# A change to a kernel

A Trainium2 kernel in raw Bass. Each change is traced through the code before it is run; then its result is given, and at the end why.

## The inputs

From the reference program:

~~~python
D_MODEL = 1024
BATCH = 1
SEQ = 256
DEPTH = 2
GRID_W = 64
CTX_LEN = 256
HEAD_DIM = 64
ATTN_DIM = D_MODEL // 2
N_Q_HEADS = ATTN_DIM // HEAD_DIM
N_KV_HEADS = N_Q_HEADS // 4
Q_PER_KV = N_Q_HEADS // N_KV_HEADS
KV_DIM = N_KV_HEADS * HEAD_DIM
GMLP_DIM = D_MODEL - ATTN_DIM
GMLP_GROUP_DIM = 128
N_GMLP_GROUPS = GMLP_DIM // GMLP_GROUP_DIM
CHUNK = 128
MIX_DIM = ATTN_DIM + GMLP_DIM
IN_DIM = ATTN_DIM + 2 * KV_DIM + 2 * GMLP_DIM
FF_DIM = 4 * D_MODEL
Q_BLOCK = 128
ROPE_THETA = 10000.0
EPS = 1e-6
N_MOD = 6
N_DIFF_HEADS = 4
DIFF_V_DIM = 2 * HEAD_DIM
DIFF_QK = N_DIFF_HEADS * 2 * HEAD_DIM
DIFF_WIDTH = N_DIFF_HEADS * DIFF_V_DIM
N_FOX_HEADS = 8
FOX_WIDTH = N_FOX_HEADS * HEAD_DIM
N_BUCKETS = 32
MAX_DISTANCE = 128
N_KEYS = 128
N_EXPERTS = N_KEYS * N_KEYS
PEER_HEADS = 8
PEER_TOPK = 16
PEER_QDIM = 256
PEER_HALF = PEER_QDIM // 2
TOKEN_BLOCK = 128
IN_SIZES = (DIFF_QK, DIFF_QK, DIFF_WIDTH, FOX_WIDTH, FOX_WIDTH, FOX_WIDTH, N_FOX_HEADS, D_MODEL, D_MODEL)
def setup_inputs(seed=0):
    out = dict(first_inputs(seed))
    for name, value in second_inputs(seed + 1).items():
        if name != "x":
            out[name + "_2"] = value
    return out
def setup_inputs(seed=0):
    import zlib
    import numpy as np
    out = dict(_drawn_inputs(seed))
    spreads = {}
    factors = {'norm1_g': 4.072,
     'q_norm_g': 8.0,
     'k_norm_g': 8.0,
     'gmlp_norm_g': 6.82,
     'b_spatial': 6.988,
     'norm2_g': 2.834,
     'norm1_g_2': 7.261,
     'b_forget_2': 8.0,
     'diff_lambda_2': 8.0,
     'diff_subln_g_2': 52.488,
     'norm2_g_2': 59.383,
     'final_norm_g_2': 8.412}
    for name, (base, spread) in spreads.items():
        noise = np.random.default_rng([zlib.crc32(name.encode()), seed]).standard_normal(out[name].shape)
        drawn = base * np.exp(spread * noise) if base else spread * noise
        out[name] = __import__('jax').numpy.asarray(drawn.astype(out[name].dtype))
    for name, factor in factors.items():
        out[name] = (out[name] * factor).astype(out[name].dtype)
    return out
~~~

## The kernel

This version passes the check below. Parts that the changes do not touch are left out, as marked.

~~~python
import math
from contextlib import ExitStack
import numpy as np
import concourse.bass as bass
from concourse import mybir
F32 = mybir.dt.float32
U32 = mybir.dt.uint32
ALU = mybir.AluOpType
ACT = mybir.ActivationFunctionType
AX = mybir.AxisListType
P = 128
D = 1024
KD = D // P
LAYERS = 2
LAT = 2
TILES = 4
SEQ = LAT * P
HD = 64
AH, AKV = 8, 2
QW, KVW, GW = 512, 128, 512
ZW = QW + 2 * KVW
FF = 4 * D
EPS = 1e-6
CH = 512
SLOTS = 4
SCALE = HD ** -0.5
DH, FH = 4, 8
W2IN = 5128
FFCOL = 3072
PH, TOPK, NK = 8, 16, 128
NE = NK * NK
CONSTS = 13
CHUNKS_A, CHUNKS_B = 68, 18
PICKS = PH * TOPK
ROWS = 16
HALF = ROWS // 2
NEG = -1.0e30
REL = 384
def t5_bucket(dist, buckets=32, far=128):
    n = np.maximum(dist, 0)
    exact = buckets // 2
    nf = np.maximum(n, 1).astype(np.float32)
    large = exact + (np.log(nf / np.float32(exact)) / np.float32(math.log(far / exact))
                     * np.float32(buckets - exact)).astype(np.int32)
    return np.where(n < exact, n, np.minimum(large, buckets - 1))
# ... lines 46 to 55 left out
    onehot = np.zeros((33, REL), np.float32)
    onehot[t5_bucket(dist), np.arange(REL)] = dist >= 0
    onehot[32] = np.where(dist >= 0, 0.0, NEG)
# ... lines 59 to 61 left out
    pickv = np.zeros((2, 2, P), np.float32)
    pickv[np.arange(2), np.arange(2)] = 1.0
# ... lines 64 to 70 left out
def build(nc, A, out):
    ctx = ExitStack()
    with ctx:
        ctx.enter_context(nc.allow_non_contiguous_dma("small strided loads"))
        def sb(name, shape, dt=F32):
            return ctx.enter_context(nc.sbuf_tensor(name, shape, dt))
        def sem(name):
            return ctx.enter_context(nc.semaphore(name))
        def spread(ap, axis, n):
            ap = ap.unsqueeze(axis)
            shape = list(ap.shape)
            shape[axis] = n
            return ap.broadcast_to(shape)
        ring = sb("ring", [P, SLOTS, KD * CH])
        x = sb("x", [P, TILES, D])
        hT = sb("hT", [P, KD, TILES * P])
        big = sb("big", [P, 16384])
        gate = sb("gate", [P, 2, 2, D])
        xn = sb("xn", [P, 2, D])
        kT = sb("kT", [P, 2, TILES * P])
        wide = sb("wide", [P, D])
        ggain = sb("ggain", [P, GW])
        wsp = sb("wsp", [P, 4, P])
        wsT = sb("wsT", [P, 4, P])
        eye = sb("eye", [P, P])
        rows = sb("rows", [72, P])
        cols = sb("cols", [P, 72])
        cond = sb("cond", [P, 16])
        pickv = sb("pickv", [2, 2, P])
        rope = sb("rope", [P, LAT, 2, HD])
        modcol = sb("modcol", [P, 4, KD, 2])
        modA = sb("modA", [P, 2, KD, 2])
# ... lines 103 to 113 left out
        rel = sb("rel", [33, DH])
# ... lines 115 to 119 left out
        pick_now = sb("pick_now", [P, 2, HALF], U32)
        bias_rows = nc.dram_tensor("bias_rows", [DH, P, REL], F32).ap()
        h1T = big[:, :].rearrange("p (b t) -> p b t", t=TILES * P)
        modrow = big[0:2, 0:6 * D]
        bmod = big[0:2, 6 * D:12 * D]
        z = big[:, 0:3072].rearrange("p (t n) -> p t n", t=TILES)
        ug = big[:, 3072:7168].rearrange("p (a t n) -> p a t n", a=2, t=TILES)
        gm = big[:, 7168:9216].rearrange("p (t n) -> p t n", t=TILES)
# ... lines 128 to 131 left out
        tB = big[:, 14976:15616]
        qn = big[:, 15616:16384]
        gq = wide[:, 0:640]
        onehot = kT[0:33, 0, 0:REL]
        brow = kT[0:DH, 1, 0:REL]
        dfT = big[:, 0:4096].rearrange("p (a b t) -> p a b t", a=4, b=4)
        dfv = big[:, 4096:6144].rearrange("p (a t n) -> p a t n", a=2, t=LAT)
        sig = big[:, 6144:10240].rearrange("p (a b t) -> p a b t", a=2, b=KD)
# ... lines 140 to 174 left out
        bank = [ctx.enter_context(nc.psum_tensor(f"bank{i}", [P, 512], F32)) for i in range(8)]
        FIRST = ["col", "rel", "mod", "modT", "gate", "xTv", "xTs", "z", "ws", "qkT", "sp", "s",
                 "pT", "o", "mT", "y", "f1", "f2"]
        SECOND = {"BxTv": 4, "BxTs": 4, "proj": 36, "ff": 1, "sk": 1, "Bs": 32, "BpT": 24, "Bo": 4,
                  "yT": 4, "mg": 8, "By": 4, "q2": 16, "sc": 8, "acc": 2}
        filled = {f: sem("filled_" + f) for f in FIRST + list(SECOND)}
        emptied = {f: sem("emptied_" + f) for f in FIRST + list(SECOND)}
        landed = [sem(f"chunk_landed{i}") for i in range(SLOTS)]
        chunk_used = sem("chunk_used")
        consts_in, x_in, bmod_in, wide_in = sem("consts_in"), sem("x_in"), sem("bmod_in"), sem("wide_in")
        bias_out, bias_in, final_in = sem("bias_out"), sem("bias_in"), sem("final_in")
        modA_ready = sem("modA_ready")
        xn_ready, qn_ready, vn_ready = sem("xn_ready"), sem("qn_ready"), sem("vn_ready")
        nm_ready, pv_done, mix_ready = sem("nm_ready"), sem("pv_done"), sem("mix_ready")
        layer_done = sem("layer_done")
        result_ready, out_done = sem("result_ready"), sem("out_done")
        row_in = [sem(f"row_in{i}") for i in range(ROWS)]
        VROWS = [j for j in range(ROWS) if j % 4 == 3]
        PROWS = [j for j in range(ROWS) if j % 4 != 3]
        NV, NP, RUN = len(VROWS), len(PROWS), PICKS // ROWS
        PER = {"Bxn": 4, "ff_z": 1, "ff_e": 1, "c_ready": 1, "p_ready": 32, "w_ready": 8,
# ... lines 196 to 200 left out
        S = {f: sem(f) for f in PER}
# ... lines 202 to 204 left out
        class Side:
            def __init__(self):
                self.layer, self.n, self.held = None, {}, [None] * 8
            def at(self, n, name):
                return n if self.layer is None else self.layer * PER[name] + n
            def next(self, fam):
                self.n[fam] = self.n.get(fam, 0) + 1
                return self.at(self.n[fam], fam)
            def freed(self, b):
                if self.held[b] is None:
                    return (consts_in, 16 * CONSTS) if self.layer is None else (layer_done, self.layer + 1)
                old, n = self.held[b]
                return emptied[old], self.at(n, old)
            def claim(self, fam, b):
                self.n[fam] = self.n.get(fam, 0) + 1
                self.held[b] = (fam, self.n[fam])
                return bank[b]
            def new_layer(self, layer):
                self.layer, self.n, self.held = layer, {}, [None] * 8
        GROUPS, n = [], 0
        for kind, heads, maps in ((0, DH, 2), (1, FH, 1)):
# ... lines 226 to 228 left out
                    n += maps
        GROUP_OF = [g for g, (kind, *_) in enumerate(GROUPS) for _ in range(2 - kind)]
        LAST_GROUP = [3, 7, 15, 23]
        @block.sync
        def _(sp):
            count = 0
            def put(src, slot):
                k, w = src.shape[1], src.shape[2]
                dst = ring[:, slot, 0:k * w].rearrange("p (k n) -> p k n", k=k)
                sp.dma_start(dst, src).then_inc(landed[slot], 16)
            def chunk(src):
                nonlocal count
                if count >= SLOTS:
                    sp.wait_ge(chunk_used, count - SLOTS + 1)
                put(src, count % SLOTS)
                count += 1
            for layer in range(LAYERS):
                w = A["w_mod"][layer].rearrange("(k p) n -> p k n", p=P)
                for c in range(12):
                    chunk(w[:, :, c * CH:(c + 1) * CH])
                w = A["w_in"][layer].rearrange("(k p) n -> p k n", p=P)
                for a, b in ((0, 512), (512, 768), (768, 1280), (1280, 1792)):
                    chunk(w[:, :, a:b])
                w = A["w_out"][layer].rearrange("(k p) n -> p k n", p=P)
                for c in range(2):
                    chunk(w[:, :, c * CH:(c + 1) * CH])
                w = A["w_ff1"][layer].rearrange("(k p) n -> p k n", p=P)
                for c in range(8):
                    chunk(w[:, :, c * CH:(c + 1) * CH])
                w = A["w_ff2"][layer].rearrange("(c k p) n -> c p k n", p=P, k=KD)
                for h in range(2):
                    for c in range(4):
                        chunk(w[c, :, :, h * CH:(h + 1) * CH])
            assert count == CHUNKS_A
            with sp.Fori(0, LAYERS) as l:
                c = 0
                def chunk_of_layer(src):
                    nonlocal c
                    sp.wait_ge(chunk_used, l * CHUNKS_B + CHUNKS_A + max(0, c - SLOTS + 1))
                    sp.nop(nofuse=True)
                    put(src, c % SLOTS)
                    c += 1
                def of_layer(name):
                    w = A[name].rearrange("l (k p) n -> l p k n", p=P)
                    return w[bass.ds(l, 1)].rearrange("l p k n -> (l p) k n")
                w = of_layer("w_in_2")
                for a in (0, 512, 1024, 1536, 2048, 2560, 3080, 3592, 4104, 4616):
                    chunk_of_layer(w[:, :, a:a + CH])
                chunk_of_layer(of_layer("w_diff_o_2"))
                chunk_of_layer(of_layer("w_fox_o_2"))
                for name, m in (("w_out_2", 2), ("w_query_2", 4)):
                    w = of_layer(name)
                    for i in range(m):
                        chunk_of_layer(w[:, :, i * CH:(i + 1) * CH])
                assert c == CHUNKS_B
            sp.wait_ge(result_ready, 1)
            sp.dma_start(out.rearrange("o (t p) n -> (o p) t n", p=P), xn[:, :, :]).then_inc(out_done, 16)
            sp.wait_ge(out_done, 16)
        @block.gpsimd
        def _(pool):
            me = Side()
            def load(dst, src, s):
                pool.dma_start(dst, src).then_inc(s, 16)
            load(eye[:, :], A["eye"], consts_in)
            load(rows[0:8, :], A["c"].rearrange("a (k p) -> (a k) p", p=P), consts_in)
            load(rows[8:16, :], A["c_ctx"].rearrange("(k p) -> k p", p=P), consts_in)
            for i, name in enumerate(("norm1_g", "norm2_g", "norm1_g_2")):
                load(rows[16 + 16 * i:32 + 16 * i, :], A[name].rearrange("l (k p) -> (l k) p", p=P), consts_in)
            load(rows[64:72, :], A["b_spatial"].rearrange("l g p -> (l g) p"), consts_in)
            load(onehot, A["onehot"], consts_in)
            load(rel[0:32, :], A["rel_bias_2"], consts_in)
            load(rel[32:33, :], A["ones4"], consts_in)
            load(pickv[:, :, :], A["pickv"].rearrange("a (b p) -> a b p", b=2), consts_in)
            load(rope[:, :, :, :], A["rope"].rearrange("(t p) (a n) -> p t a n", p=P, a=2), consts_in)
            load(iota[:, :], A["iota16"].broadcast_to([P, 16]), consts_in)
            load(x[:, 0:2, :], A["x"].rearrange("o (t p) n -> (o p) t n", p=P), x_in)
            load(x[:, 2:4, :], A["ctx"].rearrange("o (t p) n -> (o p) t n", p=P), x_in)
            for layer in range(LAYERS):
                if layer:
                    pool.wait_ge(filled["f2"], 2 * TILES)
                load(bmod, A["b_mod"][layer:layer + 1, :].broadcast_to([2, 6 * D]), bmod_in)
                for a in range(AH + AKV):
                    g = A["q_norm_g" if a < AH else "k_norm_g"][layer:layer + 1]
                    load(gq[:, a * HD:(a + 1) * HD], g.broadcast_to([P, HD]), wide_in)
                load(ggain[:, :], A["gmlp_norm_g"][layer:layer + 1].broadcast_to([P, GW]), wide_in)
                load(wsp[:, :, :], A["w_spatial"][layer].rearrange("g p q -> p g q"), wide_in)
                if layer == 0:
                    pool.wait_ge(emptied["rel"], 1)
                    load(bias_rows, spread(brow, 1, P), bias_out)
            pool.wait_ge(bias_out, 16)
            pool.wait_ge(layer_done, 1)
            load(bias, bass.AP(tensor=bias_rows.tensor, offset=P - 1, ap=[[REL - 1, P], [P * REL, DH], [1, SEQ]]), bias_in)
            load(mask, A["mask"], bias_in)
# ... lines 322 to 326 left out
                def of_layer(name):
                    return A[name][bass.ds(l, 1)]
# ... lines 329 to 372 left out
        def _(pe):
            me = Side()
            chunks = 0
            def next_chunk():
                nonlocal chunks
                slot, n = chunks % SLOTS, chunks // SLOTS + 1
                if me.layer is None:
                    pe.wait_ge(landed[slot], 16 * n)
                else:
                    before = len(range(slot, CHUNKS_A, SLOTS))
                    pe.wait_ge(landed[slot], me.at(16 * (n + before), f"landed{slot}"))
                chunks += 1
                return slot
            def fill(fam, ins):
                ins.then_inc(filled[fam], 1)
            read = 0
            def used(m=1):
                nonlocal read
                read += m
            def tell(ins):
                nonlocal read
                if read:
                    ins.then_inc(chunk_used, read)
                    read = 0
            def norm_T(fams, source, ready, tiles, name=None, first=0):
                for t in range(tiles):
                    pe.wait_ge(ready, me.at(first + t + 1, name))
                    for half, fam in enumerate(fams):
                        pe.wait_ge(*me.freed((2 * t + half) % 8))
                        o = me.claim(fam, (2 * t + half) % 8)
                        for b in range(4):
                            k = 4 * half + b
                            last = nc.tensor.transpose(o[:, b * P:(b + 1) * P], source(t)[:, k * P:(k + 1) * P], eye[:, :])
                            if b == 0:
                                tell(last)
                        fill(fam, last)
            def product(o, lhs, rhs):
                n = len(lhs)
                last = None
                for k in range(n):
                    last = nc.tensor.matmul(o, lhs[k], rhs[k], start=k == 0, stop=k == n - 1)
                    if k == 0 and n == KD:
                        tell(last)
                return last
            pe.wait_ge(consts_in, 16 * CONSTS)
            pe.wait_ge(*me.freed(0))
            fill("col", nc.tensor.transpose(me.claim("col", 0)[:, 0:72], rows[:, :], eye[0:72, 0:72]))
            pe.wait_ge(*me.freed(1))
            fill("rel", nc.tensor.matmul(me.claim("rel", 1)[0:DH, 0:REL], rel[:, :], onehot, start=True, stop=True))
            pe.wait_ge(emptied["col"], me.at(1, "col"))
            units, tiles_before = 0, 0
            for layer in range(LAYERS):
                NT = TILES if layer == 0 else LAT
                for c in range(12):
                    slot = next_chunk()
                    pe.wait_ge(*me.freed(c % 8))
                    o = me.claim("mod", c % 8)
                    last = product(o[0:2, :], [cond[:, k::KD] for k in range(KD)],
                                   [ring[:, slot, k * CH:(k + 1) * CH] for k in range(KD)])
                    fill("mod", last)
                    used()
                pe.wait_ge(emptied["mod"], me.at(me.n["mod"], "mod"))
                pe.wait_ge(*me.freed(4))
                o = me.claim("modT", 4)
                for i, kind in enumerate((0, 1, 3, 4)):
                    for k in range(KD):
                        at = (i * KD + k) * 2
                        last = nc.tensor.transpose(o[:, at:at + 2], modrow[:, kind * D + k * P:kind * D + (k + 1) * P],
                                                   eye[0:2, 0:2])
                        if at == 0:
                            tell(last)
                fill("modT", last)
                b = 5
                for g, kind in enumerate((2, 5)):
                    for v in range(2 if layer == 0 else 1):
                        for half in range(2):
                            pe.wait_ge(*me.freed(b % 8))
                            o = me.claim("gate", b % 8)
                            at = kind * D + half * CH
                            fill("gate", nc.tensor.matmul(o[:, :], pickv[:, v, :], modrow[:, at:at + CH],
                                                          start=True, stop=True))
                            b += 1
                norm_T(("xTv", "xTs"), lambda t: xn[:, t % 2, :], xn_ready, TILES, first=tiles_before)
# ... lines 456 to 459 left out
                for c in range(4):
                    slot, w = next_chunk(), (512, 256, 512, 512)[c]
                    for t in range(TILES if c == 1 else NT):
                        pe.wait_ge(*me.freed(b % 8))
                        o = me.claim("z", b % 8)
                        last = product(o[:, 0:w], [hT[:, k, t * P:(t + 1) * P] for k in range(KD)],
# ... lines 466 to 500 left out
                N = NT * AH
# ... lines 502 to 541 left out
                for half in range(2):
                    slot = next_chunk()
                    for t in range(NT):
                        pe.wait_ge(*me.freed((half * NT + t) % 8))
                        o = me.claim("y", (half * NT + t) % 8)
                        last = product(o[:, :], [hT[:, k, t * P:(t + 1) * P] for k in range(KD)],
# ... lines 548 to 554 left out
                for c in range(8):
                    slot = next_chunk()
                    for i in range(4):
                        pe.wait_ge(*me.freed((c * 4 + i) % 8))
                        o = me.claim("f1", (c * 4 + i) % 8)
                        last = product(o[:, 0:NT * P],
                                       [ring[:, slot, k * CH + i * P:k * CH + (i + 1) * P] for k in range(KD)],
                                       [hT[:, k, 0:NT * P] for k in range(KD)])
                        fill("f1", last)
                    used()
                for half in range(2):
                    outs = []
                    for t in range(NT):
                        pe.wait_ge(*me.freed(half * NT + t))
                        outs.append(me.claim("f2", half * NT + t))
                    for c in range(4):
                        slot = next_chunk()
                        if half == 0:
                            pe.wait_ge(emptied["f1"], me.at(me.n["f1"] - 32 + 8 * (c + 1), "f1"))
                        for t in range(NT):
                            for k in range(KD):
# ... lines 576 to 580 left out
                            if c == 3:
                                fill("f2", last)
                        used()
            tell(pe.drain())
            with pe.Fori(0, LAYERS) as l:
                me.new_layer(l)
                chunks = 0
# ... lines 588 to 591 left out
                b = 4
                def columns(fam, slot, block, w=CH):
                    nonlocal b
                    pe.wait_ge(*me.freed(b % 8))
                    o = me.claim(fam, b % 8)
                    last = product(o[:, 0:SEQ], [ring[:, slot, k * w + block * P:k * w + (block + 1) * P] for k in range(KD)],
                                   [h2[:, k, :] for k in range(KD)])
                    fill(fam, last)
                    b += 1
                    return last
# ... lines 602 to 749 left out
        def _(act):
            me = Side()
            def free(fam, ins):
                ins.then_inc(emptied[fam], 1)
            act.wait_ge(filled["col"], me.next("col"))
            nc.scalar.activation(cols[:, :], bank[0][:, 0:72], ACT.Copy)
            free("col", nc.scalar.activation(cond[:, :], bank[0][:, 0:16], ACT.Silu))
            act.wait_ge(filled["rel"], me.next("rel"))
            free("rel", nc.scalar.activation(brow, bank[1][0:DH, 0:REL], ACT.Copy))
            units = 0
            for layer in range(LAYERS):
                NT = TILES if layer == 0 else LAT
                b = 5
                for g in range(2):
                    for v in range(2 if layer == 0 else 1):
                        for half in range(2):
                            act.wait_ge(filled["gate"], me.next("gate"))
                            free("gate", nc.scalar.activation(gate[:, g, v, half * CH:(half + 1) * CH],
                                                              bank[b % 8][:, :], ACT.Copy))
                            b += 1
                def norm_evac(which, tiles):
                    act.wait_ge(modA_ready, layer + 1)
                    for t in range(tiles):
                        act.wait_ge(filled["xTs"], me.next("xTs"))
                        for i in range(4):
                            k = 4 + i
                            last = nc.scalar.activation(hT[:, k, t * P:(t + 1) * P],
                                                        bank[(2 * t + 1) % 8][:, i * P:(i + 1) * P], ACT.Identity,
                                                        bias=modcol[:, 2 * which, k, t // 2:t // 2 + 1],
                                                        scale=modA[:, which, k, t // 2:t // 2 + 1])
                        free("xTs", last)
                norm_evac(0, TILES)
                b = 0
                for c in range(4):
                    for t in range(TILES if c == 1 else NT):
# ... lines 785 to 793 left out
                act.wait_ge(filled["ws"], me.next("ws"))
                free("ws", nc.scalar.activation(wsT[:, :, :].rearrange("p g n -> p (g n)"), bank[b % 8][:, :], ACT.Copy))
                b += 1
                if layer == 0:
                    act.wait_ge(bias_out, 16)
                for t in range(TILES):
                    if t < NT:
                        act.wait_ge(filled["qkT"], me.next("qkT"))
# ... lines 802 to 809 left out
                N = NT * AH
# ... lines 811 to 924 left out
        def _(dve):
            me = Side()
            v = nc.vector
            def flush():
                return dve.drain()
            def free(fam, ins):
                ins.then_inc(emptied[fam], 1)
            def rstd(o, i, n):
                w = i.shape[1]
                m, y, a, b = (nw[:, k, 0:w] for k in range(4))
                v.tensor_scalar(m, i, 1.0 / n, EPS, ALU.mult, ALU.add)
                flush()
                v.tensor_single_scalar(a.bitcast(U32), m.bitcast(U32), 1, ALU.logical_shift_right)
                flush()
                v.tensor_scalar(y.bitcast(U32), a.bitcast(U32), -1.0, float(0x5F3759DF), ALU.mult, ALU.add)
                flush()
                for step in range(3):
                    v.tensor_tensor(a, y, y, ALU.mult)
                    flush()
                    v.scalar_tensor_tensor(b, a, -0.5, m, ALU.mult, ALU.mult)
                    flush()
                    v.scalar_tensor_tensor(y if step < 2 else o, b, 1.5, y, ALU.add, ALU.mult)
                    flush()
            def row_stats(tiles):
                for t in range(tiles):
                    v.tensor_tensor_reduce(out=xn[:, t % 2, :], in0=x[:, t, :], in1=x[:, t, :], scale=1.0,
                                           scalar=0.0, op0=ALU.mult, op1=ALU.add, accum_out=ss[:, t:t + 1])
                    if t % 2:
                        flush()
                rstd(rst[:, 0:tiles], ss[:, 0:tiles], D)
            def row_norm(t, o):
                return v.tensor_scalar(o, x[:, t, :], rst[:, t:t + 1], None, ALU.mult)
            dve.wait_ge(emptied["col"], me.at(1, "col"))
            dve.wait_ge(x_in, 32)
            v.memset(st[:, :], 1.0)
            flush()
            transposed, units = 0, 0
            for layer in range(LAYERS):
                NT = TILES if layer == 0 else LAT
                dve.wait_ge(bmod_in, 16 * (layer + 1))
                for c in range(12):
                    dve.wait_ge(filled["mod"], me.next("mod"))
                    at = slice(c * CH, (c + 1) * CH)
                    free("mod", v.tensor_tensor(modrow[:, at], bank[c % 8][0:2, :], bmod[:, at], ALU.add))
                dve.wait_ge(filled["modT"], me.next("modT"))
                free("modT", v.tensor_copy(modcol[:, :, :, :].rearrange("p a k v -> p (a k v)"), bank[4][:, 0:64]))
                flush()
                for which in range(2):
                    g = cols[:, 16 + 16 * which + 8 * layer:24 + 16 * which + 8 * layer]
                    v.scalar_tensor_tensor(modA[:, which, :, :], modcol[:, 2 * which + 1, :, :], 1.0,
                                           spread(g, 2, 2), ALU.add, ALU.mult)
                flush().then_inc(modA_ready, 1)
                def norm(which, tiles):
                    nonlocal transposed
                    if transposed:
                        dve.wait_ge(filled["xTs"], transposed)
                    row_stats(tiles)
                    for t in range(tiles + 1):
                        if t < tiles:
                            if transposed + t - 2 >= 0:
                                dve.wait_ge(filled["xTs"], transposed + t - 1)
                            row_norm(t, xn[:, t % 2, :]).then_inc(xn_ready, 1)
                        if t >= 1:
                            dve.wait_ge(filled["xTv"], me.next("xTv"))
                            u = t - 1
                            for i in range(4):
                                last = v.tensor_scalar(hT[:, i, u * P:(u + 1) * P], bank[2 * u % 8][:, i * P:(i + 1) * P],
                                                       modA[:, which, i, u // 2:u // 2 + 1],
                                                       modcol[:, 2 * which, i, u // 2:u // 2 + 1], ALU.mult, ALU.add)
                            free("xTv", last)
                    transposed += tiles
# ... lines 996 to 998 left out
                def heads(ap, t):
                    return ap[:, (0 if t < NT else AH) * HD:(AH + AKV) * HD].rearrange("p (h n) -> p h n", n=HD)
                def head_stats(t):
                    return st[:, t * 10 + (0 if t < NT else AH):t * 10 + 10]
# ... lines 1003 to 1071 left out
                N = NT * AH
                def attn_out(t):
                    w = rs[:, t * AH:(t + 1) * AH]
                    dve.wait_ge(pv_done, units + (t + 1) * AH)
                    v.reciprocal(rr[:, :], w)
                    flush()
                    free("o", v.tensor_tensor(z[:, t, 0:512].rearrange("p (h n) -> p h n", n=HD),
                                              bank[6 + t % 2][:, :].rearrange("p (h n) -> p h n", n=HD),
                                              spread(rr[:, :], 2, HD), ALU.mult))
                    flush().then_inc(mix_ready, 1)
# ... lines 1082 to 1093 left out
                def gated(fam, which, at, banks):
                    for half in range(2):
                        for t in range(NT):
                            dve.wait_ge(filled[fam], me.next(fam))
                            cut = slice(half * CH, (half + 1) * CH)
                            tmp = xn[:, t % 2, 0:CH]
                            free(fam, v.tensor_tensor(tmp, bank[banks(half, t)][:, :], gate[:, which, t // 2, cut], ALU.mult))
                            flush()
                            v.tensor_tensor(x[:, t, cut], x[:, t, cut], tmp, ALU.add)
                            flush()
                gated("y", 0, 0, lambda half, t: (half * NT + t) % 8)
                norm(1, NT)
                for c in range(32):
                    dve.wait_ge(filled["f1"], me.next("f1"))
                    s = bank[c % 8][:, 0:NT * P]
                    v.tensor_scalar(xn[:, c % 2, 0:NT * P], s, 0.0, None, ALU.max)
                    flush()
                    free("f1", v.tensor_tensor(h1T[:, c, 0:NT * P], s, xn[:, c % 2, 0:NT * P], ALU.mult))
                gated("f2", 1, 0, lambda half, t: half * NT + t)
            v.memset(layerE[:, :], 0.0)
            flush().then_inc(layer_done, 1)
            dve.wait_ge(bias_in, 32)
            with dve.Fori(0, LAYERS) as l:
# ... lines 1117 to 1120 left out
                for t in range(LAT):
                    row_norm(t, xn[:, t, :]).then_inc(S["Bxn"], 1)
                for t in range(LAT):
                    dve.wait_ge(filled["BxTv"], me.next("BxTv"))
# ... lines 1125 to 1338 left out
def used():
    raise NotImplementedError
_INS = ["x", "c", "ctx", "c_ctx", "w_mod", "b_mod", "norm1_g", "w_in", "q_norm_g", "k_norm_g",
# ... lines 1342 to 1345 left out
def kernel(**inputs):
# ... lines 1347 to 1351 left out
    for name, a in {**named, **constants()}.items():
        arrays[f"in_{name}"] = a
        views[name] = nc.dram_tensor(f"in_{name}", a.shape, mybir.dt.from_np(a.dtype), kind="ExternalInput").ap()
    out = nc.dram_tensor("out_x", (1, SEQ, D), F32, kind="ExternalOutput").ap()
# ... lines 1356 to 1359 left out
~~~

## The check

Each version is built for the chip and then run in the instruction-level simulator with its race detector on. The run must end, and the outputs must be finite and agree with the reference within bounds. A version can fail by a data race, a semaphore race, a deadlock, NaN or inf, wrong values, a read of memory that it has not written, or a refusal by the build. The simulator fills memory that was never written with NaN and refuses most reads of bytes that still belong to an earlier tile.

## Change 1, to the kernel above

~~~diff
--- before.py
+++ after.py
@@ -29,7 +29,7 @@
 FFCOL = 3072
 PH, TOPK, NK = 8, 16, 128
 NE = NK * NK
-CONSTS = 13
+VECTORS, CONSTS = 7, 9
 CHUNKS_A, CHUNKS_B = 68, 18
 PICKS = PH * TOPK
 ROWS = 16
@@ -95,8 +95,8 @@
         eye = sb("eye", [P, P])
         rows = sb("rows", [72, P])
         cols = sb("cols", [P, 72])
-        cond = sb("cond", [P, 16])
-        pickv = sb("pickv", [2, 2, P])
+        cond = sb("cond", [P, KD, 32])
+        pickv = sb("pickv", [P, 2, P])
         rope = sb("rope", [P, LAT, 2, HD])
         modcol = sb("modcol", [P, 4, KD, 2])
         modA = sb("modA", [P, 2, KD, 2])
@@ -120,8 +120,9 @@
         pick_now = sb("pick_now", [P, 2, HALF], U32)
         bias_rows = nc.dram_tensor("bias_rows", [DH, P, REL], F32).ap()
         h1T = big[:, :].rearrange("p (b t) -> p b t", t=TILES * P)
-        modrow = big[0:2, 0:6 * D]
-        bmod = big[0:2, 6 * D:12 * D]
+        modrow = [kT[:, 0, :], kT[:, 1, :], wsT[:, :, :].rearrange("p g n -> p (g n)")]
+        bmod = [wide[:, 0:CH], wide[:, CH:2 * CH], ggain[:, :]]
+        modt = xn[:, :, CH:2 * CH]
         z = big[:, 0:3072].rearrange("p (t n) -> p t n", t=TILES)
         ug = big[:, 3072:7168].rearrange("p (a t n) -> p a t n", a=2, t=TILES)
         gm = big[:, 7168:9216].rearrange("p (t n) -> p t n", t=TILES)
@@ -132,8 +133,8 @@
         tB = big[:, 14976:15616]
         qn = big[:, 15616:16384]
         gq = wide[:, 0:640]
-        onehot = kT[0:33, 0, 0:REL]
-        brow = kT[0:DH, 1, 0:REL]
+        onehot = hT[0:33, 4, 0:REL]
+        brow = hT[0:DH, 5, 0:REL]
         dfT = big[:, 0:4096].rearrange("p (a b t) -> p a b t", a=4, b=4)
         dfv = big[:, 4096:6144].rearrange("p (a t n) -> p a t n", a=2, t=LAT)
         sig = big[:, 6144:10240].rearrange("p (a b t) -> p a b t", a=2, b=KD)
@@ -181,9 +182,9 @@
         emptied = {f: sem("emptied_" + f) for f in FIRST + list(SECOND)}
         landed = [sem(f"chunk_landed{i}") for i in range(SLOTS)]
         chunk_used = sem("chunk_used")
-        consts_in, x_in, bmod_in, wide_in = sem("consts_in"), sem("x_in"), sem("bmod_in"), sem("wide_in")
+        vectors_in, consts_in, x_in, bmod_in, wide_in = sem("vectors_in"), sem("consts_in"), sem("x_in"), sem("bmod_in"), sem("wide_in")
         bias_out, bias_in, final_in = sem("bias_out"), sem("bias_in"), sem("final_in")
-        modA_ready = sem("modA_ready")
+        cond_zero, modA_ready = sem("cond_zero"), sem("modA_ready")
         xn_ready, qn_ready, vn_ready = sem("xn_ready"), sem("qn_ready"), sem("vn_ready")
         nm_ready, pv_done, mix_ready = sem("nm_ready"), sem("pv_done"), sem("mix_ready")
         layer_done = sem("layer_done")
@@ -242,10 +243,11 @@
                     sp.wait_ge(chunk_used, count - SLOTS + 1)
                 put(src, count % SLOTS)
                 count += 1
+            def mod_chunk(layer, c):
+                chunk(A["w_mod"][layer].rearrange("(k p) n -> p k n", p=P)[:, :, c * CH:(c + 1) * CH])
+            for c in range(12):
+                mod_chunk(0, c)
             for layer in range(LAYERS):
-                w = A["w_mod"][layer].rearrange("(k p) n -> p k n", p=P)
-                for c in range(12):
-                    chunk(w[:, :, c * CH:(c + 1) * CH])
                 w = A["w_in"][layer].rearrange("(k p) n -> p k n", p=P)
                 for a, b in ((0, 512), (512, 768), (768, 1280), (1280, 1792)):
                     chunk(w[:, :, a:b])
@@ -255,10 +257,14 @@
                 w = A["w_ff1"][layer].rearrange("(k p) n -> p k n", p=P)
                 for c in range(8):
                     chunk(w[:, :, c * CH:(c + 1) * CH])
+                    if layer == 0:
+                        mod_chunk(1, c)
                 w = A["w_ff2"][layer].rearrange("(c k p) n -> c p k n", p=P, k=KD)
                 for h in range(2):
                     for c in range(4):
                         chunk(w[c, :, :, h * CH:(h + 1) * CH])
+                        if layer == 0 and h == 0:
+                            mod_chunk(1, 8 + c)
             assert count == CHUNKS_A
             with sp.Fori(0, LAYERS) as l:
                 c = 0
@@ -289,24 +295,21 @@
             me = Side()
             def load(dst, src, s):
                 pool.dma_start(dst, src).then_inc(s, 16)
-            load(eye[:, :], A["eye"], consts_in)
-            load(rows[0:8, :], A["c"].rearrange("a (k p) -> (a k) p", p=P), consts_in)
-            load(rows[8:16, :], A["c_ctx"].rearrange("(k p) -> k p", p=P), consts_in)
-            for i, name in enumerate(("norm1_g", "norm2_g", "norm1_g_2")):
-                load(rows[16 + 16 * i:32 + 16 * i, :], A[name].rearrange("l (k p) -> (l k) p", p=P), consts_in)
-            load(rows[64:72, :], A["b_spatial"].rearrange("l g p -> (l g) p"), consts_in)
             load(onehot, A["onehot"], consts_in)
             load(rel[0:32, :], A["rel_bias_2"], consts_in)
             load(rel[32:33, :], A["ones4"], consts_in)
-            load(pickv[:, :, :], A["pickv"].rearrange("a (b p) -> a b p", b=2), consts_in)
+            for q in range(4):
+                load(pickv[32 * q:32 * q + 2, :, :], A["pickv"].rearrange("a (b p) -> a b p", b=2), consts_in)
             load(rope[:, :, :, :], A["rope"].rearrange("(t p) (a n) -> p t a n", p=P, a=2), consts_in)
             load(iota[:, :], A["iota16"].broadcast_to([P, 16]), consts_in)
-            load(x[:, 0:2, :], A["x"].rearrange("o (t p) n -> (o p) t n", p=P), x_in)
-            load(x[:, 2:4, :], A["ctx"].rearrange("o (t p) n -> (o p) t n", p=P), x_in)
             for layer in range(LAYERS):
                 if layer:
-                    pool.wait_ge(filled["f2"], 2 * TILES)
-                load(bmod, A["b_mod"][layer:layer + 1, :].broadcast_to([2, 6 * D]), bmod_in)
+                    pool.wait_ge(emptied["sp"], me.at(TILES, "sp"))
+                for c in range(12):
+                    q = 32 * (c % 4)
+                    load(bmod[c // 4][q:q + 2, :], A["b_mod"][layer:layer + 1, c * CH:(c + 1) * CH].broadcast_to([2, CH]),
+                         bmod_in)
+                pool.wait_ge(emptied["mod"], me.at(12 * (layer + 1), "mod"))
                 for a in range(AH + AKV):
                     g = A["q_norm_g" if a < AH else "k_norm_g"][layer:layer + 1]
                     load(gq[:, a * HD:(a + 1) * HD], g.broadcast_to([P, HD]), wide_in)
@@ -414,42 +417,53 @@
                     if k == 0 and n == KD:
                         tell(last)
                 return last
-            pe.wait_ge(consts_in, 16 * CONSTS)
+            pe.wait_ge(vectors_in, 16 * VECTORS)
             pe.wait_ge(*me.freed(0))
             fill("col", nc.tensor.transpose(me.claim("col", 0)[:, 0:72], rows[:, :], eye[0:72, 0:72]))
-            pe.wait_ge(*me.freed(1))
-            fill("rel", nc.tensor.matmul(me.claim("rel", 1)[0:DH, 0:REL], rel[:, :], onehot, start=True, stop=True))
             pe.wait_ge(emptied["col"], me.at(1, "col"))
+            def modulation(b):
+                slot = next_chunk()
+                pe.wait_ge(*me.freed(b))
+                o = me.claim("mod", b)
+                for i in range(2):
+                    for g in range(4):
+                        k = 2 * g + i
+                        last = nc.tensor.matmul(o[32 * g:32 * g + 32, :], cond[:, k, :], ring[:, slot, k * CH:(k + 1) * CH],
+                                                start=i == 0, stop=i == 1)
+                        if i == g == 0:
+                            tell(last)
+                fill("mod", last)
+                used()
+            for c in range(12):
+                modulation(c % 8)
+            pe.wait_ge(consts_in, 16 * CONSTS)
+            pe.wait_ge(*me.freed(5))
+            fill("rel", nc.tensor.matmul(me.claim("rel", 5)[0:DH, 0:REL], rel[:, :], onehot, start=True, stop=True))
             units, tiles_before = 0, 0
             for layer in range(LAYERS):
                 NT = TILES if layer == 0 else LAT
-                for c in range(12):
-                    slot = next_chunk()
-                    pe.wait_ge(*me.freed(c % 8))
-                    o = me.claim("mod", c % 8)
-                    last = product(o[0:2, :], [cond[:, k::KD] for k in range(KD)],
-                                   [ring[:, slot, k * CH:(k + 1) * CH] for k in range(KD)])
-                    fill("mod", last)
-                    used()
-                pe.wait_ge(emptied["mod"], me.at(me.n["mod"], "mod"))
+                pe.wait_ge(emptied["mod"], me.at(12 * (layer + 1), "mod"))
                 pe.wait_ge(*me.freed(4))
                 o = me.claim("modT", 4)
                 for i, kind in enumerate((0, 1, 3, 4)):
                     for k in range(KD):
                         at = (i * KD + k) * 2
-                        last = nc.tensor.transpose(o[:, at:at + 2], modrow[:, kind * D + k * P:kind * D + (k + 1) * P],
-                                                   eye[0:2, 0:2])
+                        c, cut = divmod(kind * D + k * P, CH)
+                        q = 32 * (c % 4)
+                        last = nc.tensor.matmul(o[:, at:at + 2], modrow[c // 4][q:q + 2, cut:cut + P], eye[q:q + 2, q:q + 2],
+                                                start=True, stop=True)
                         if at == 0:
                             tell(last)
                 fill("modT", last)
-                b = 5
+                b = 6
                 for g, kind in enumerate((2, 5)):
                     for v in range(2 if layer == 0 else 1):
                         for half in range(2):
+                            c = kind * 2 + half
+                            q = 32 * (c % 4)
                             pe.wait_ge(*me.freed(b % 8))
                             o = me.claim("gate", b % 8)
-                            at = kind * D + half * CH
-                            fill("gate", nc.tensor.matmul(o[:, :], pickv[:, v, :], modrow[:, at:at + CH],
+                            fill("gate", nc.tensor.matmul(o[:, :], pickv[q:q + 2, v, :], modrow[c // 4][q:q + 2, :],
                                                           start=True, stop=True))
                             b += 1
                 norm_T(("xTv", "xTs"), lambda t: xn[:, t % 2, :], xn_ready, TILES, first=tiles_before)
@@ -555,13 +569,15 @@
                 for c in range(8):
                     slot = next_chunk()
                     for i in range(4):
-                        pe.wait_ge(*me.freed((c * 4 + i) % 8))
-                        o = me.claim("f1", (c * 4 + i) % 8)
+                        pe.wait_ge(*me.freed((c * 4 + i) % 7))
+                        o = me.claim("f1", (c * 4 + i) % 7)
                         last = product(o[:, 0:NT * P],
                                        [ring[:, slot, k * CH + i * P:k * CH + (i + 1) * P] for k in range(KD)],
                                        [hT[:, k, 0:NT * P] for k in range(KD)])
                         fill("f1", last)
                     used()
+                    if layer == 0:
+                        modulation(7)
                 for half in range(2):
                     outs = []
                     for t in range(NT):
@@ -581,6 +597,8 @@
                             if c == 3:
                                 fill("f2", last)
                         used()
+                        if layer == 0 and half == 0:
+                            modulation(7)
             tell(pe.drain())
             with pe.Fori(0, LAYERS) as l:
                 me.new_layer(l)
@@ -751,15 +769,26 @@
             me = Side()
             def free(fam, ins):
                 ins.then_inc(emptied[fam], 1)
+            def load(dst, src, s):
+                act.dma_start(dst, src).then_inc(s, 16)
+            load(eye[:, :], A["eye"], vectors_in)
+            load(rows[0:8, :], A["c"].rearrange("a (k p) -> (a k) p", p=P), vectors_in)
+            load(rows[8:16, :], A["c_ctx"].rearrange("(k p) -> k p", p=P), vectors_in)
+            for i, name in enumerate(("norm1_g", "norm2_g", "norm1_g_2")):
+                load(rows[16 + 16 * i:32 + 16 * i, :], A[name].rearrange("l (k p) -> (l k) p", p=P), vectors_in)
+            load(rows[64:72, :], A["b_spatial"].rearrange("l g p -> (l g) p"), vectors_in)
+            load(x[:, 0:2, :], A["x"].rearrange("o (t p) n -> (o p) t n", p=P), x_in)
+            load(x[:, 2:4, :], A["ctx"].rearrange("o (t p) n -> (o p) t n", p=P), x_in)
             act.wait_ge(filled["col"], me.next("col"))
             nc.scalar.activation(cols[:, :], bank[0][:, 0:72], ACT.Copy)
-            free("col", nc.scalar.activation(cond[:, :], bank[0][:, 0:16], ACT.Silu))
+            act.wait_ge(cond_zero, 1)
+            free("col", nc.scalar.activation(cond[:, :, 0:2], bank[0][:, 0:16].rearrange("p (v k) -> p k v", v=2), ACT.Silu))
             act.wait_ge(filled["rel"], me.next("rel"))
-            free("rel", nc.scalar.activation(brow, bank[1][0:DH, 0:REL], ACT.Copy))
+            free("rel", nc.scalar.activation(brow, bank[5][0:DH, 0:REL], ACT.Copy))
             units = 0
             for layer in range(LAYERS):
                 NT = TILES if layer == 0 else LAT
-                b = 5
+                b = 6
                 for g in range(2):
                     for v in range(2 if layer == 0 else 1):
                         for half in range(2):
@@ -778,6 +807,8 @@
                                                         bias=modcol[:, 2 * which, k, t // 2:t // 2 + 1],
                                                         scale=modA[:, which, k, t // 2:t // 2 + 1])
                         free("xTs", last)
+                if layer == 0:
+                    act.wait_ge(bias_out, 16)
                 norm_evac(0, TILES)
                 b = 0
                 for c in range(4):
@@ -794,8 +825,6 @@
                 act.wait_ge(filled["ws"], me.next("ws"))
                 free("ws", nc.scalar.activation(wsT[:, :, :].rearrange("p g n -> p (g n)"), bank[b % 8][:, :], ACT.Copy))
                 b += 1
-                if layer == 0:
-                    act.wait_ge(bias_out, 16)
                 for t in range(TILES):
                     if t < NT:
                         act.wait_ge(filled["qkT"], me.next("qkT"))
@@ -954,18 +983,33 @@
                 rstd(rst[:, 0:tiles], ss[:, 0:tiles], D)
             def row_norm(t, o):
                 return v.tensor_scalar(o, x[:, t, :], rst[:, t:t + 1], None, ALU.mult)
+            v.memset(cond[:, :, :], 0.0).then_inc(cond_zero, 1)
             dve.wait_ge(emptied["col"], me.at(1, "col"))
             dve.wait_ge(x_in, 32)
             v.memset(st[:, :], 1.0)
-            flush()
+            def modulation(c, b):
+                q = 32 * (c % 4)
+                dve.wait_ge(filled["mod"], me.next("mod"))
+                row, spare = modrow[c // 4][q:q + 2, :], [modt[q:q + 2, i, :] for i in range(2)]
+                v.tensor_copy(row, bank[b][0:2, :])
+                v.tensor_copy(spare[0], bank[b][32:34, :])
+                v.tensor_copy(spare[1], bank[b][64:66, :])
+                flush()
+                v.tensor_tensor(row, row, spare[0], ALU.add)
+                flush()
+                v.tensor_copy(spare[0], bank[b][96:98, :])
+                v.tensor_tensor(row, row, spare[1], ALU.add)
+                flush()
+                v.tensor_tensor(row, row, spare[0], ALU.add)
+                flush()
+                free("mod", v.tensor_tensor(row, row, bmod[c // 4][q:q + 2, :], ALU.add))
+                flush()
+            dve.wait_ge(bmod_in, 16 * 12)
+            for c in range(12):
+                modulation(c, c % 8)
             transposed, units = 0, 0
             for layer in range(LAYERS):
                 NT = TILES if layer == 0 else LAT
-                dve.wait_ge(bmod_in, 16 * (layer + 1))
-                for c in range(12):
-                    dve.wait_ge(filled["mod"], me.next("mod"))
-                    at = slice(c * CH, (c + 1) * CH)
-                    free("mod", v.tensor_tensor(modrow[:, at], bank[c % 8][0:2, :], bmod[:, at], ALU.add))
                 dve.wait_ge(filled["modT"], me.next("modT"))
                 free("modT", v.tensor_copy(modcol[:, :, :, :].rearrange("p a k v -> p (a k v)"), bank[4][:, 0:64]))
                 flush()
@@ -1105,10 +1149,17 @@
                 norm(1, NT)
                 for c in range(32):
                     dve.wait_ge(filled["f1"], me.next("f1"))
-                    s = bank[c % 8][:, 0:NT * P]
+                    s = bank[c % 7][:, 0:NT * P]
                     v.tensor_scalar(xn[:, c % 2, 0:NT * P], s, 0.0, None, ALU.max)
                     flush()
                     free("f1", v.tensor_tensor(h1T[:, c, 0:NT * P], s, xn[:, c % 2, 0:NT * P], ALU.mult))
+                    if layer == 0 and c % 4 == 3:
+                        if c == 3:
+                            dve.wait_ge(bmod_in, 2 * 16 * 12)
+                        modulation(c // 4, 7)
+                if layer == 0:
+                    for c in range(8, 12):
+                        modulation(c, 7)
                 gated("f2", 1, 0, lambda half, t: half * NT + t)
             v.memset(layerE[:, :], 0.0)
             flush().then_inc(layer_done, 1)
~~~

### Trace

1. The diff, in order.
- `VECTORS, CONSTS = 7, 9`.
- `cond` becomes `[P, 8, 32]`; `pickv` becomes `[P, 2, P]`.
- `modrow` moves to `kT`/`wsT`, `bmod` to `wide`/`ggain`; new `modt` in `xn[:, :, 512:1024]`.
- `onehot`, `brow` move to `hT[:, 4]`, `hT[:, 5]`.
- New semaphores `vectors_in`, `cond_zero`.
- Sync: layer 1 `w_mod` chunks interleave with `w_ff1`, `w_ff2`.
- Pool: nine loads leave; `pickv` goes to four quadrants; 12 `bmod` loads; new waits on `emptied["sp"]`, `emptied["mod"]`.
- PE: `modulation` in four column tiles; `rel` to bank 5; `modT` by matmul at partition `q`; gates from `b = 6`; `f1` on `% 7`; `modulation(7)`.
- ACT: takes the nine loads; Silu rearranged; `bias_out` wait moves up.
- DVE: memset of `cond`; `modulation`; one `flush` removed; `f1` on `% 7`.

2. Load counts. `vectors_in`: eye, 2 rows, 3 gains, `b_spatial` = 7, wait 112. `consts_in`: onehot, 2 rel, 4 pickv, rope, iota = 9, wait 144; `freed` of an unheld bank waits for the same 144. `x_in`: 2 loads, wait 32. `bmod_in`: waits 192 and 384, and the second dozen is issued only after `emptied["mod"] >= 12`, which follows the wait for 192. Every wait is a full count.

3. Chunk order. Sync: 12 mod, 4 in, 2 out, (ff1, mod) × 8, (ff2, mod) × 4, ff2 × 4, then layer 1 without mod: 12 + 34 + 22 = 68 = `CHUNKS_A`. PE calls `next_chunk` in the same order. In `modulation`, `tell` sits on the first matmul and `fill` on the eighth, so they are separate instructions. The release lags one chunk against 4 slots. After chunk 11, `modT` tells at `at == 0`. The `tell` inside `f2` is in lines left out.

4. `cond`. The memset increments `cond_zero`; ACT waits `cond_zero, 1` before Silu. `"p (v k) -> p k v"` gives `cond[p, k, v]` = column `8v + k`, the same as the old `k::KD`. Columns 2..31 are zero, so rows 2..31 of each output quadrant are finite. PE reads after `emptied["col"] >= 1`.

5. PE `modulation`. Quadrant g receives k = 2g with `start=True`, then k = 2g+1. Do four open groups in one bank clear each other's bits? The Trainium skill, "PSUM — Partial Sum Buffer", says the clear covers the bank only on the quadrants written, and that different column tiles may share a bank. All four use K = 128 from partition 0, so one row tile. The four partial sums cover k = 0..7.

6. DVE `modulation`. c = 0: q = 0, `kT[:, 0]`; c = 5: q = 32, `kT[:, 1]`; c = 11: q = 96, `wsT`. Each copy has one PSUM input. Each add has both SBUF inputs at `q`. `spare[0]` is rewritten only after a `flush`; the unflushed pair touches `spare[0]` and `row`/`spare[1]`, disjoint. The removed `flush` followed the memset of `st`, and the first `flush` in `modulation` covers it. `modt` is columns 512..1023, while `f1` and `gated` use 0..511. `row_stats` writes `xn` after the closing `flush`.

7. Banks at the start. mod c = 0..11 take 0..7, 0..3. `rel` on bank 5 waits `emptied["mod"] >= 6`. `modT` on bank 4 waits for 12. Layer 0 gates take 6, 7, 0..5; bank 4 waits `emptied["modT"]`, bank 5 `emptied["rel"]`. ACT uses the same `b = 6`.

8. `modT` matmuls. `c, cut = divmod(kind * D + k * P, CH)`: kind 0 gives c = 0, 1; kind 1 gives 2, 3; kind 3 gives 6, 7; kind 4 gives 8, 9. So q runs 0, 32, 64, 96, 64, 96, 0, 32, four matmuls each. The arithmetic holds: `[2, 128]ᵀ @ eye[q:q+2, q:q+2]` is the transpose, and `start=True` on each is harmless since nothing accumulates. But all 32 write `o[:, at:at + 2]` of bank 4 on all 128 partitions. At `at = 6` the operands start at partition 0; at `at = 8` they start at 32. The Trainium skill, "TensorE: Matmul & The Clock Gate", says the operand start partition sets the row tile and that matmuls in distinct row groups run concurrently, though they start and end in order. Its PSUM page says different row tiles cannot access one bank at the same time, that software must synchronise them, and that such writes gave wrong sums silently at 1-2 columns. Is there a wait or drain between `at = 6` and `at = 8`? The loop holds only `tell(last)` at `at == 0`, an increment. The old transposes all read partitions 0:2, one row tile. This is a new bank conflict, seven tile changes per layer, in program text on every schedule.

9. Gate matmuls. c = 4, 5 and 10, 11 give q = 0, 32, 64, 96, and `pickv` is loaded at each. Each matmul has its own bank behind `freed`, so the row tiles do not share one.

10. `brow`, `onehot` in `hT`. ACT waits `filled["rel"]`, then `bias_out, 16`, before `norm_evac` writes `hT[:, 4..7]`. DVE writes only `hT[:, 0..3]` there. Pool issues `bias_rows` after `emptied["mod"] >= 12` and `emptied["rel"] >= 1`; neither depends on `norm_evac`. No cycle.

11. Layer 0 feed-forward. `f1` n = 32 lands on bank 31 % 7 = 3 on both engines. Bank 7 alternates PE and DVE through `filled["mod"]`/`emptied["mod"]` 13..24. `f2` half 0 holds banks 0..3; half 1 claims bank 7 after `emptied["mod"] >= 24`, which DVE gives before `gated("f2")`. `kT` and `wsT` are overwritten after `filled["f1"] >= 4`, later than the attention matmuls on PE.

12. Removed waits in layer 1. The old mod loop waited for all eight `f2` banks before `gate` was rewritten. Now g = 0 takes banks 6, 7, waiting `emptied["f2"]` 7 and 8; g = 1 follows on banks 0, 1. `gate[:, 1]` is therefore written after its last read. `gq`, `ggain`, `wsp` reload after `emptied["mod"] >= 24`.

13. Layer 1 `bmod` overwrites `gq` and `ggain` after `emptied["sp"] >= 4`. Their readers and the freeing of `sp` are left out; not decidable here. The SBUF total cannot be formed; printed tensors come to 207,520 bytes, with `cond` up 960.

14. Weighing. Counts, chunk order, aliases and bank hand-overs close on printed lines. Step 8 does not close: unsynchronised TensorE writes from different row tiles into bank 4, met in layer 0 right after `rel`, earlier than anything open in step 13. The forecast is a PSUM bank conflict at the first change of `q` in `modT`; a pass remains possible if the detector accepts queue order between these matmuls.

Verdict before the run: it fails with a data race (chance of passing: 35 in 100).

### Result

The version failed with a data race.

~~~text
PsumBankConflict: PSUM bank conflict (core 0): PE WRITE(bank4) and the earlier PE WRITE(bank4) both use PSUM bank 4, partitions 0-31, and nothing orders them: the earlier instruction is PE instruction #102 and engine PE is only synchronized with PE instructions through #97. PSUM collision: two Tensor Engine matmuls from different row tiles (stationary operands at SBUF partitions 0 and 32, tiling mode 32x128) write the same PSUM bank quadrant (partitions 0-127 and 0-127) without ordering. The PE array runs different row tiles of one tiling mode concurrently; on trn2 this is NRT error 1004 (PSUM_COLLISION) at 4 or more fp32 columns per matmul and silently wrong sums at 1-2 columns.
Prior Instruction I-1046 :  PE Matmult out=[dt.float32@bank4_set+6:[[512, 128], [1, 2]]] in=[dt.float32@eye_set:[[128, 2], [1, 2]], dt.float32@kT_set+384:[[1024, 2], [1, 128]]] start_tensor_calc=True stop_tensor_calc=True tile_size=(32, 128) tile_position=(0, 0) 
Current Instruction I-1047 :  PE Matmult out=[dt.float32@bank4_set+8:[[512, 128], [1, 2]]] in=[dt.float32@eye_set+4128:[[128, 2], [1, 2]], dt.float32@kT_set+32768:[[1024, 2], [1, 128]]] start_tensor_calc=True stop_tensor_calc=True tile_size=(32, 128) tile_position=(32, 0) 
~~~

## Trying a fix

Step 8 found this fault. I-1046 is the `modT` matmul at `at = 6` with operands at partition 0; I-1047 is the one at `at = 8`, at partition 32. PE is instruction #102's engine, synchronized only through #97. Each of the seven changes of `q` needs a completion wait.

~~~diff
--- before.py
+++ after.py
@@ -185,5 +185,5 @@
         vectors_in, consts_in, x_in, bmod_in, wide_in = sem("vectors_in"), sem("consts_in"), sem("x_in"), sem("bmod_in"), sem("wide_in")
         bias_out, bias_in, final_in = sem("bias_out"), sem("bias_in"), sem("final_in")
-        cond_zero, modA_ready = sem("cond_zero"), sem("modA_ready")
+        cond_zero, modA_ready, row_done = sem("cond_zero"), sem("modA_ready"), sem("row_done")
         xn_ready, qn_ready, vn_ready = sem("xn_ready"), sem("qn_ready"), sem("vn_ready")
         nm_ready, pv_done, mix_ready = sem("nm_ready"), sem("pv_done"), sem("mix_ready")
@@ -451,4 +451,7 @@
                         c, cut = divmod(kind * D + k * P, CH)
                         q = 32 * (c % 4)
+                        if at and cut == 0:
+                            last.then_inc(row_done, 1)
+                            pe.wait_ge(row_done, me.next("row_done"))
                         last = nc.tensor.matmul(o[:, at:at + 2], modrow[c // 4][q:q + 2, cut:cut + P], eye[q:q + 2, q:q + 2],
                                                 start=True, stop=True)
~~~

`cut == 0` marks every change of `q`; the matmul before it increments `row_done`, and PE waits for counts 1 to 7, then 8 to 14. That matmul carries neither `tell` nor `fill`, so no increment is doubled, and PE waits only on its own finished work. Gates keep separate banks. One more semaphore is taken. The main risk is a second fault in layer 1, where readers of `wide` and `ggain` rest on left-out lines. Chance of passing: 80 in 100.

The patched version passed the check.

The run confirms that ordering the seven changes of `q` is enough for the check (the patched version was not run on a chip). The patch cures the fault: `row_done` counts completed matmuls. It gives up the overlap between row tiles at those seven points in each layer and takes one semaphore. A separate bank for each row tile would be another mend, with the bank claims and the DVE copy into `modcol` changed to match.

## Why change 1 failed

The rule comes from the Trainium skill, "PSUM — Partial Sum Buffer": different row tiles may not write one bank and quadrant at once, and software must order them. Disjoint columns do not help. The original transposes were safe because all read partitions 0:2, one row tile.

A chip would be harmed too: page and message both report silently wrong sums at 1-2 columns, and these matmuls write 2 (this kernel on a chip: not run).

The trace in hindsight. Step 8 decided it.

Step 13 is false in "printed tensors come to 207,520 bytes": with `rel` (16) and `pick_now` (64) the sum is 207,600.

The doubt in step 14, whether queue order is accepted between these matmuls, is settled: it is not. The version built, so the space question is closed.

Steps 3 (`tell` inside `f2`) and 13 (readers of `gq` and `ggain`) rested on left-out lines. The patched version keeps that code unchanged, which clears it in the simulator only.

To carry over. When a change spreads matmul operands over start partitions 0, 32, 64 and 96, list the row tile and the PSUM bank and quadrant of each consecutive matmul. Two row tiles of one tiling mode writing one bank and quadrant need separate banks, or a wait or an explicit drain between them, even at disjoint columns.
